# Row softmax of logits plus a clipped relative-position bias

A Trainium2 kernel in Tile, and a series of changes to it. Each change is traced through the code, then its result is given.

Each of the 128 partitions owns 264 consecutive rows of 2112 logits, and the rows pass through four buffers `X[0]` to `X[3]`, six at a time, with three rows in the first and last group. The sync queue loads, the vector engine adds the bias and takes the negated row maximum, the scalar engine computes the exponential with its row sum and later issues the stores, and the vector engine scales by the reciprocal sum in between. The bias of all rows of a partition is one sliding table in the PSUM tile `M`; `strip` copies the window needed by 24 rows into `F`, and `part` picks each row's 2112 columns from it. Hand-written semaphores order everything, among them `ld` and `st` per buffer for the DMAs, `added`, `expd` and `scaled` between the engines, and `inv` and `dve` for the vector engine's own writes. The vector, scalar and sync queues each run their own ten-trip loop, with a tail for the last rows.

## The reference

~~~python
import numpy as np
def setup_inputs():
    B, H, S = (2, 8, 2112)
    max_rel = 16
    return {'logits': np.random.randn(B, H, S, S).astype(np.float32), 'rel_bias': np.random.randn(H, 2 * max_rel + 1).astype(np.float32)}
def reference(logits, rel_bias):
    B, H, S, _ = logits.shape
    max_rel = 16
    pos = np.arange(S)
    rel = pos[:, None] - pos[None, :]
    rel_clipped = np.clip(rel, -max_rel, max_rel) + max_rel
    bias = rel_bias[:, rel_clipped].copy()
    logits = logits + bias[None, :, :, :]
    logits = logits - logits.max(axis=-1, keepdims=True)
    exp = np.exp(logits)
    return (exp / exp.sum(axis=-1, keepdims=True)).astype(np.float32)
import numpy as _np_drawn
_drawn = setup_inputs
def setup_inputs():
    _np_drawn.random.seed(92544728)
    return _drawn()
~~~

## The kernel

This version passes the check below.

~~~python
from contextlib import ExitStack
import concourse.bass as bass
import concourse.tile as tile
from concourse import bass_utils, mybir
from concourse._compat import with_exitstack
FP32 = mybir.dt.float32
I32 = mybir.dt.int32
EXP = mybir.ActivationFunctionType.Exp
ALU = mybir.AluOpType
ENG = mybir.EngineType
@with_exitstack
def kernel_body(
    ctx: ExitStack,
    tc: tile.TileContext,
    logits: bass.AP,
    rel_bias: bass.AP,
    out: bass.AP,
):
    nc = tc.nc
    P = 128
    B, H, S, S2 = logits.shape
    assert S == S2
    MR = 16
    W = 2 * MR + 1
    ROWS = B * H * S // P
    PB = S // ROWS
    assert ROWS * P == B * H * S and PB * ROWS == S and PB == H == 8
    R = 6
    NBUF = 4
    STEP = R * NBUF
    HALF = R // 2
    N = (ROWS - 2 * HALF) // R + 2
    LOOP = (N - 2) // NBUF * STEP
    assert ROWS == (N - 2) * R + 2 * HALF and N % NBUF == 1
    MW = S + ROWS - 1
    FW = S + STEP - 1
    BIG = 3.0e38
    io = ctx.enter_context(tc.tile_pool(name="io", bufs=1))
    X = [io.tile([P, R * S], FP32, tag=f"X{b}", name=f"X{b}") for b in range(NBUF)]
    F = io.tile([P, FW], FP32, tag="F", name="F")
    rbS = io.tile([P, W], FP32, tag="rbS", name="rbS")
    nmax = io.tile([P, STEP], FP32, tag="nmax", name="nmax")
    tot = io.tile([P, STEP], FP32, tag="tot", name="tot")
    rec = io.tile([P, STEP], FP32, tag="rec", name="rec")
    ip = io.tile([P, 3, PB], I32, tag="ip", name="ip")
    ps = ctx.enter_context(tc.tile_pool(name="ps", bufs=1, space=bass.MemoryType.PSUM))
    M = ps.tile([P, 4096], FP32, tag="M", name="M")
    def view(t, offset, dims):
        return bass.AP(tensor=t.tensor, offset=t.offset + offset, ap=[[list(t.ap[0])[0], P]] + dims)
    def rows(t, j, n):
        return bass.AP(tensor=t.tensor, offset=t.offset + j * S, ap=[[ROWS * S, P], [1, n * S]])
    with tc.tile_critical(no_gpsimd_drain=True):
        ld = [nc.alloc_semaphore(f"ld{b}") for b in range(NBUF)]
        st = [nc.alloc_semaphore(f"st{b}") for b in range(NBUF)]
        added = nc.alloc_semaphore("added")
        expd = nc.alloc_semaphore("expd")
        scaled = nc.alloc_semaphore("scaled")
        inv = nc.alloc_semaphore("inv")
        rb = nc.alloc_semaphore("rb")
        idx = nc.alloc_semaphore("idx")
        dve = nc.alloc_semaphore("dve")
        landed = tc.alloc_semaphore("landed")
        def take(eng, sem, n):
            eng.wait_ge(sem, n).then_inc(sem, -n)
        def load(j, b, n=R):
            nc.sync.dma_start(out=X[b][:, 0 : n * S], in_=rows(logits, j, n)).then_inc(ld[b], 16)
        def store(j, b, n=R, sem=None):
            take(nc.scalar, scaled, n)
            nc.scalar.dma_start(out=rows(out, j, n), in_=X[b][:, 0 : n * S]).then_inc(sem or st[b], 16)
        v = nc.vector
        done = [0]
        def then(ins):
            done[0] += 1
            ins.then_inc(dve, 1)
        def settle():
            v.wait_ge(dve, done[0])
        then(v.memset(F[:, 0 : H * W], 0.0))
        nc.scalar.wait_ge(dve, 1)
        nc.scalar.dma_start(
            out=bass.AP(tensor=F.tensor, offset=F.offset, ap=[[PB * list(F.ap[0])[0], P // PB], [1, H * W]]),
            in_=bass.AP(
                tensor=rel_bias.tensor, offset=rel_bias.offset, ap=[[0, P // PB], [1, H * W]]
            ),
        ).then_inc(rb, 16)
        load(0, 0, HALF)
        for n in range(1, NBUF - 1):
            load(HALF + (n - 1) * R, n)
        load(HALF + (NBUF - 2) * R, NBUF - 1)
        nc.gpsimd.iota(ip[:, 0], pattern=[[0, PB]], base=0, channel_multiplier=1).then_inc(idx, 1)
        nc.gpsimd.iota(ip[:, 2], pattern=[[1, PB]], base=0, channel_multiplier=0).then_inc(idx, 1)
        SC = H * W
        mask = [F[:, SC + i * PB : SC + (i + 1) * PB] for i in range(9)]
        dp, dh, eq, hm, gt, le, lt, ra, rz = mask
        Q = 32
        RB, RT, RC, RW = [SC + 9 * PB + 2 * Q * i for i in range(4)]
        then(v.memset(F[:, RB : RB + 2 * Q], 0.0))
        v.wait_ge(idx, 2)
        then(v.tensor_scalar(out=ip[:, 1], in0=ip[:, 0], scalar1=3, scalar2=7,
                             op0=ALU.logical_shift_right, op1=ALU.bitwise_and))
        settle()
        then(v.tensor_tensor(out=dh, in0=ip[:, 1], in1=ip[:, 2], op=ALU.subtract))
        then(v.tensor_scalar(out=ip[:, 0], in0=ip[:, 0], scalar1=7, scalar2=None, op0=ALU.bitwise_and))
        settle()
        then(v.tensor_tensor(out=dp, in0=ip[:, 0], in1=ip[:, 2], op=ALU.subtract))
        then(v.tensor_scalar(out=hm, in0=dh, scalar1=0.0, scalar2=None, op0=ALU.is_equal))
        settle()
        for m, op in ((eq, ALU.is_equal), (gt, ALU.is_gt), (le, ALU.is_le), (lt, ALU.is_lt)):
            then(v.tensor_scalar(out=m, in0=dp, scalar1=0.0, scalar2=None, op0=op))
        v.wait_ge(rb, 16)
        settle()
        then(v.tensor_tensor(
            out=view(F, 0, [[W, H], [1, W]]), in0=view(F, 0, [[W, H], [1, W]]),
            in1=view(F, SC + 3 * PB, [[1, H], [0, W]]), op=ALU.mult))
        settle()
        then(v.tensor_reduce(out=F[:, RB : RB + W], in_=view(F, 0, [[1, W], [W, H]]),
                             axis=mybir.AxisListType.X, op=ALU.add))
        settle()
        then(v.transpose(out=F[:, RT : RT + 2 * Q], in_=F[:, RB : RB + 2 * Q]))
        settle()
        then(v.tensor_copy(out=view(F, RC, [[Q, 2], [PB, Q // PB], [1, PB]]),
                           in_=view(F, RT, [[Q, 2], [PB, Q // PB], [0, PB]])))
        settle()
        then(v.transpose(out=F[:, RW : RW + 2 * Q], in_=F[:, RC : RC + 2 * Q]))
        settle()
        then(v.tensor_copy(out=rbS[:, :], in_=F[:, RW : RW + W]))
        settle()
        low, high = rbS[:, W - 1 : W], rbS[:, 0:1]
        then(v.tensor_scalar(out=ra, in0=gt, scalar1=low, scalar2=None, op0=ALU.mult))
        then(v.tensor_scalar(out=rz, in0=gt, scalar1=low, scalar2=None, op0=ALU.mult))
        then(v.tensor_tensor(
            out=view(F, 0, [[W, PB], [1, W]]), in0=view(F, SC + 2 * PB, [[1, PB], [0, W]]),
            in1=view(rbS, W - 1, [[0, PB], [-1, W]]), op=ALU.mult))
        settle()
        then(v.scalar_tensor_tensor(out=ra, in0=le, scalar=high, in1=ra, op0=ALU.mult, op1=ALU.add))
        then(v.scalar_tensor_tensor(out=rz, in0=lt, scalar=high, in1=rz, op0=ALU.mult, op1=ALU.add))
        settle()
        U = HALF + ROWS - 1 - MR
        then(v.tensor_tensor(
            out=view(M, U, [[ROWS, PB], [1, W]]), in0=view(F, 0, [[W, PB], [1, W]]),
            in1=view(F, SC + 8 * PB, [[1, PB], [0, W]]), op=ALU.add))
        then(v.tensor_copy(out=view(M, U + W, [[ROWS, PB], [1, ROWS - W]]),
                           in_=view(F, SC + 7 * PB, [[1, PB], [0, ROWS - W]])))
        then(v.tensor_copy(out=M[:, 0:U], in_=low.to_broadcast([P, U])))
        then(v.tensor_copy(out=M[:, U + PB * ROWS : HALF + MW], in_=high.to_broadcast([P, HALF + MW - U - PB * ROWS])))
        settle()
        def strip(j):
            v.tensor_copy(out=F[:, :], in_=M[:, bass.ds(HALF + ROWS - STEP - j, FW)]).then_inc(dve, 1)
        def add(b, bias, n=R):
            take(v, ld[b], 16)
            for r in range(n):
                x = X[b][:, r * S : (r + 1) * S]
                v.tensor_tensor_reduce(
                    out=x, in0=x, in1=bias(r), scale=-1.0, scalar=BIG,
                    op0=ALU.add, op1=ALU.min, accum_out=nmax[:, b * R + r : b * R + r + 1],
                ).then_inc(added, 1)
        def part(r0):
            return lambda r: F[:, STEP - 1 - r0 - r : STEP - 1 - r0 - r + S]
        def exps(b, n=R):
            for r in range(n):
                x = X[b][:, r * S : (r + 1) * S]
                take(nc.scalar, added, 1)
                nc.scalar.activation(
                    out=x, in_=x, func=EXP, scale=-1.0, bias=nmax[:, b * R + r : b * R + r + 1],
                    accum_out=tot[:, b * R + r : b * R + r + 1],
                ).then_inc(expd, 1)
        def scale(b, n=R):
            for r0 in range(0, n, HALF):
                c = b * R + r0
                take(v, expd, HALF)
                v.reciprocal(out=rec[:, c : c + HALF], in_=tot[:, c : c + HALF]).then_inc(inv, 1)
                take(v, inv, 1)
                for r in range(r0, r0 + HALF):
                    x = X[b][:, r * S : (r + 1) * S]
                    v.tensor_scalar_mul(out=x, in0=x, scalar1=rec[:, b * R + r : b * R + r + 1]).then_inc(scaled, 1)
        v.sem_inc(dve, -done[0])
        add(0, lambda r: M[:, HALF + ROWS - 1 - r : HALF + ROWS - 1 - r + S], HALF)
        strip(HALF)
        scale(0, HALF)
        with nc.Fori(HALF, HALF + LOOP - STEP + 1, STEP, engines=[ENG.DVE]) as j:
            take(v, dve, 1)
            for i in range(NBUF):
                add((i + 1) % NBUF, part(i * R))
                scale((i + 1) % NBUF)
            strip(j + STEP)
        take(v, dve, 1)
        for i in range(NBUF):
            n = R if i < NBUF - 1 else HALF
            add((i + 1) % NBUF, part(i * R), n)
            scale((i + 1) % NBUF, n)
        exps(0, HALF)
        store(0, 0, HALF)
        with nc.Fori(HALF, HALF + LOOP - STEP + 1, STEP, engines=[ENG.Activation]) as j:
            for i in range(NBUF):
                exps((i + 1) % NBUF)
                store(j + i * R, (i + 1) % NBUF)
        for i in range(NBUF):
            n = R if i < NBUF - 1 else HALF
            exps((i + 1) % NBUF, n)
            store(HALF + LOOP + i * R, (i + 1) % NBUF, n, None if i < NBUF - 1 else landed)
        first = HALF + (NBUF - 1) * R
        with nc.Fori(first, first + LOOP - STEP + 1, STEP, engines=[ENG.SP]) as j:
            for b in range(NBUF):
                take(nc.sync, st[b], 16)
                load(j + b * R, b)
        take(nc.sync, st[0], 16)
        load(ROWS - HALF, 0, HALF)
        for b in range(1, NBUF):
            take(nc.sync, st[b], 16)
    nc.sync.wait_ge(landed, nc.sync.to_reg(16), synchronizes=[nc.sync.lower_ap(out)])
_INS = ['logits', 'rel_bias']
_OUTS = [((2, 8, 2112, 2112), 'float32')]
def kernel(**inputs):
    import numpy as _np
    import concourse.bacc as _bacc
    import concourse.tile as _tile
    from concourse import mybir as _mybir
    from concourse.bass_utils import run_bass_kernel_spmd as _run
    nc = _bacc.Bacc("TRN2", target_bir_lowering=False, num_devices=1)
    arrays, args = {}, []
    for name in _INS:
        a = _np.ascontiguousarray(inputs[name])
        if a.dtype.kind in "iu":
            a = a.astype(_np.int64)
        arrays[f"in_{name}_dram"] = a
        args.append(nc.dram_tensor(f"in_{name}_dram", a.shape, _mybir.dt.from_np(a.dtype), kind="ExternalInput").ap())
    for i, (shape, dtype) in enumerate(_OUTS):
        dt = _mybir.dt.from_np(_np.dtype(dtype))
        args.append(nc.dram_tensor(f"out_{i}_dram", shape, dt, kind="ExternalOutput").ap())
    with _tile.TileContext(nc) as tc:
        kernel_body(tc, *args)
    r = _run(nc, [arrays], core_ids=[0])
    got = tuple(r.results[0][f"out_{i}_dram"] for i in range(len(_OUTS)))
    return got[0]
~~~

## The check

Each version is built for the chip and then run in the instruction-level simulator with its race detector on. The run must end, and the outputs must be finite and agree with the reference within bounds. A version can fail by a data race (a PSUM bank conflict among them), a semaphore race, a deadlock, NaN or inf, wrong values, a read of memory that it has not written, or a refusal by the build. The simulator fills memory that was never written with NaN and refuses most reads of bytes that still belong to an earlier tile. Tile gives a tile its slot at its first write; tiles of one tag take their slots in the order in which the code first writes them, while other ready work may be reordered; a deadlock over slots is found when the kernel is built.

## Change 1, to the kernel above

~~~diff
--- before.py
+++ after.py
@@ -35,6 +35,7 @@
     MW = S + ROWS - 1
     FW = S + STEP - 1
     BIG = 3.0e38
+    LOW, PAD = 32, 2560
     io = ctx.enter_context(tc.tile_pool(name="io", bufs=1))
     X = [io.tile([P, R * S], FP32, tag=f"X{b}", name=f"X{b}") for b in range(NBUF)]
     F = io.tile([P, FW], FP32, tag="F", name="F")
@@ -59,6 +60,7 @@
         rb = nc.alloc_semaphore("rb")
         idx = nc.alloc_semaphore("idx")
         dve = nc.alloc_semaphore("dve")
+        even = nc.alloc_semaphore("even")
         landed = tc.alloc_semaphore("landed")
         def take(eng, sem, n):
             eng.wait_ge(sem, n).then_inc(sem, -n)
@@ -83,8 +85,16 @@
             ),
         ).then_inc(rb, 16)
         load(0, 0, HALF)
+        pad = X[NBUF - 1]
+        nc.sync.dma_start(
+            out=bass.AP(tensor=pad.tensor, offset=pad.offset + LOW * list(pad.ap[0])[0],
+                        ap=[[4 * list(pad.ap[0])[0], 15], [1, PAD]]),
+            in_=bass.AP(tensor=logits.tensor, offset=logits.offset + (LOW * ROWS + HALF + (NBUF - 2) * R) * S,
+                        ap=[[4 * ROWS * S, 15], [1, PAD]]),
+        ).then_inc(even, 16)
         for n in range(1, NBUF - 1):
             load(HALF + (n - 1) * R, n)
+        take(nc.sync, even, 16)
         load(HALF + (NBUF - 2) * R, NBUF - 1)
         nc.gpsimd.iota(ip[:, 0], pattern=[[0, PB]], base=0, channel_multiplier=1).then_inc(idx, 1)
         nc.gpsimd.iota(ip[:, 2], pattern=[[1, PB]], base=0, channel_multiplier=0).then_inc(idx, 1)
@@ -134,17 +144,17 @@
         then(v.scalar_tensor_tensor(out=ra, in0=le, scalar=high, in1=ra, op0=ALU.mult, op1=ALU.add))
         then(v.scalar_tensor_tensor(out=rz, in0=lt, scalar=high, in1=rz, op0=ALU.mult, op1=ALU.add))
         settle()
-        U = HALF + ROWS - 1 - MR
+        U = ROWS - 1 - MR
         then(v.tensor_tensor(
             out=view(M, U, [[ROWS, PB], [1, W]]), in0=view(F, 0, [[W, PB], [1, W]]),
             in1=view(F, SC + 8 * PB, [[1, PB], [0, W]]), op=ALU.add))
         then(v.tensor_copy(out=view(M, U + W, [[ROWS, PB], [1, ROWS - W]]),
                            in_=view(F, SC + 7 * PB, [[1, PB], [0, ROWS - W]])))
         then(v.tensor_copy(out=M[:, 0:U], in_=low.to_broadcast([P, U])))
-        then(v.tensor_copy(out=M[:, U + PB * ROWS : HALF + MW], in_=high.to_broadcast([P, HALF + MW - U - PB * ROWS])))
+        then(v.tensor_copy(out=M[:, U + PB * ROWS : MW], in_=high.to_broadcast([P, MW - U - PB * ROWS])))
         settle()
         def strip(j):
-            v.tensor_copy(out=F[:, :], in_=M[:, bass.ds(HALF + ROWS - STEP - j, FW)]).then_inc(dve, 1)
+            v.tensor_copy(out=F[:, :], in_=M[:, bass.ds(ROWS - STEP - j, FW)]).then_inc(dve, 1)
         def add(b, bias, n=R):
             take(v, ld[b], 16)
             for r in range(n):
@@ -173,19 +183,19 @@
                     x = X[b][:, r * S : (r + 1) * S]
                     v.tensor_scalar_mul(out=x, in0=x, scalar1=rec[:, b * R + r : b * R + r + 1]).then_inc(scaled, 1)
         v.sem_inc(dve, -done[0])
-        add(0, lambda r: M[:, HALF + ROWS - 1 - r : HALF + ROWS - 1 - r + S], HALF)
-        strip(HALF)
+        add(0, lambda r: M[:, ROWS - 1 - r : ROWS - 1 - r + S], HALF)
         scale(0, HALF)
         with nc.Fori(HALF, HALF + LOOP - STEP + 1, STEP, engines=[ENG.DVE]) as j:
+            strip(j)
             take(v, dve, 1)
             for i in range(NBUF):
                 add((i + 1) % NBUF, part(i * R))
                 scale((i + 1) % NBUF)
-            strip(j + STEP)
+        strip(ROWS - STEP)
         take(v, dve, 1)
         for i in range(NBUF):
             n = R if i < NBUF - 1 else HALF
-            add((i + 1) % NBUF, part(i * R), n)
+            add((i + 1) % NBUF, part(HALF + i * R), n)
             scale((i + 1) % NBUF, n)
         exps(0, HALF)
         store(0, 0, HALF)
~~~

The change shifts the table in `M` down by `HALF` columns, issues `strip` at the loop's head and once after it, and adds an early 15-partition DMA into `X[3]` guarded by `even`. Two things are to be checked: whether every `M` and `F` offset still selects the bias of its row, and whether the early DMA has landed before the full load of `X[3]` is issued.

With `U = ROWS - 1 - MR` = 247, column t of `M` holds relative position 264·pb + 263 − t, pb being the partition's block in its head, so row j needs its window to start at 263 − j. The first `add` starts at 263 − r. `strip(j)` starts at 240 − j and `part(i * R)` at 23 − 6i − r, which sum to 263 − (j + 6i + r). After the loop `strip(ROWS - STEP)` starts at 0 and `part(HALF + i * R)` at 20 − 6i − r, which is what row 243 + 6i + r needs. The writes cover 0 to 2375, where the reads end.

Each `strip` after the first trip follows `scale(0)`, whose `take(v, expd, HALF)` pair implies that every earlier `add` finished with `F`. Eleven strips meet eleven takes of `dve`.

The early DMA raises `even` by 16, and sync waits for 16 before `load(15, 3)`. By the Trainium skill's "DMA: Bandwidth & Descriptors", the full count means the data has landed. The load then rewrites all 12672 columns.

Verdict: it passes the check.

Result: the version passed the check.

## Change 2, to the kernel above

~~~diff
--- before.py
+++ after.py
@@ -35,6 +35,7 @@
     MW = S + ROWS - 1
     FW = S + STEP - 1
     BIG = 3.0e38
+    LOW, PAD = 32, 2560
     io = ctx.enter_context(tc.tile_pool(name="io", bufs=1))
     X = [io.tile([P, R * S], FP32, tag=f"X{b}", name=f"X{b}") for b in range(NBUF)]
     F = io.tile([P, FW], FP32, tag="F", name="F")
@@ -59,6 +60,7 @@
         rb = nc.alloc_semaphore("rb")
         idx = nc.alloc_semaphore("idx")
         dve = nc.alloc_semaphore("dve")
+        even = nc.alloc_semaphore("even")
         landed = tc.alloc_semaphore("landed")
         def take(eng, sem, n):
             eng.wait_ge(sem, n).then_inc(sem, -n)
@@ -83,8 +85,16 @@
             ),
         ).then_inc(rb, 16)
         load(0, 0, HALF)
+        pad = X[NBUF - 1]
+        nc.sync.dma_start(
+            out=bass.AP(tensor=pad.tensor, offset=pad.offset + LOW * list(pad.ap[0])[0],
+                        ap=[[4 * list(pad.ap[0])[0], 15], [1, PAD]]),
+            in_=bass.AP(tensor=logits.tensor, offset=logits.offset + (LOW * ROWS + HALF + (NBUF - 2) * R) * S,
+                        ap=[[4 * ROWS * S, 15], [1, PAD]]),
+        ).then_inc(even, 16)
         for n in range(1, NBUF - 1):
             load(HALF + (n - 1) * R, n)
+        take(nc.sync, even, 16)
         load(HALF + (NBUF - 2) * R, NBUF - 1)
         nc.gpsimd.iota(ip[:, 0], pattern=[[0, PB]], base=0, channel_multiplier=1).then_inc(idx, 1)
         nc.gpsimd.iota(ip[:, 2], pattern=[[1, PB]], base=0, channel_multiplier=0).then_inc(idx, 1)
~~~

The change adds a DMA that writes 2560 columns of `X[NBUF - 1]` on 15 partitions, and makes the sync queue take `even` before the full load of that buffer. Two things are to be checked: whether the DMA's source and destination patterns stay inside `logits` and `X[NBUF - 1]`, and whether its writes are ordered before those of the full load.

The destination starts at partition `LOW` = 32 and takes fifteen partitions in steps of four, ending at partition 88, and takes columns 0 to 2559 of the 12672 in `X[3]`. The source starts at row 32·264 + 15 and steps 4·264 rows; its last run starts at row 88·264 + 15 = 23247 and its 2560 elements end in row 23248. `logits` has 33792 rows of 2112. Both patterns stay inside their tensors, and each destination element is named once.

The DMA raises `even` by 16. Sync issues the loads of `X[1]` and `X[2]`, then executes `take(nc.sync, even, 16)`, then issues `load(15, 3)`. The Trainium skill's "DMA: Bandwidth & Descriptors" says that a shared queue does not order two DMAs, but that the full count of 16 means the first has landed, so this wait orders the two writes. The load covers all 128 partitions and all columns. It alone feeds `ld[3]` here, so `take(v, ld[b], 16)` cannot pass on the early data.

Verdict: it passes the check.

Result: the version passed the check.

## Change 3, on top of change 2

~~~diff
--- before.py
+++ after.py
@@ -144,7 +144,7 @@
         then(v.scalar_tensor_tensor(out=ra, in0=le, scalar=high, in1=ra, op0=ALU.mult, op1=ALU.add))
         then(v.scalar_tensor_tensor(out=rz, in0=lt, scalar=high, in1=rz, op0=ALU.mult, op1=ALU.add))
         settle()
-        U = HALF + ROWS - 1 - MR
+        U = ROWS - 1 - MR
         then(v.tensor_tensor(
             out=view(M, U, [[ROWS, PB], [1, W]]), in0=view(F, 0, [[W, PB], [1, W]]),
             in1=view(F, SC + 8 * PB, [[1, PB], [0, W]]), op=ALU.add))
~~~

The change drops `HALF` from `U`, the column of `M` at which the band of the bias table begins, and leaves the other expressions over `M` as they were. Two things are to be checked: whether the columns read by the first `add` and by `strip` match where the band is now written, and whether the writes still cover `M` from 0 to `HALF + MW`.

The band is written by `view(M, U, [[ROWS, PB], [1, W]])`, now from `U` = 264 − 1 − 16 = 247. Column t of `M` therefore holds the bias of relative position 264·pb + 263 − t, clipped, where pb is the partition's block in its head. The first `add` reads from `HALF + ROWS - 1 - r` = 266 − r. `strip` starts at 243 − j and `part` adds 23 − r0 − r, so every other row also starts at 266 minus its index. Row j at column k thus receives the entry of relative position 264·pb + j − k − 3.

That entry differs from the right one for relative positions −15 to 18, so a position of 0 receives the bias of −3. The error touches only these diagonals, so the softmax's normalisation does not cancel it.

The writes cover 0 to 247, 247 to 2359 and 2359 to `HALF + MW` = 2378, and the reads end at 2378. No unwritten column is read, and the output is finite but wrong around every row's diagonal.

Verdict: it gives wrong values.

Result: the version gave wrong values.

~~~text
output 0 (2, 8, 2112, 2112): relative error 2.331e-01 (under 2e-2 is asked for); farthest at (0, 3, 130, 123): 0.031373023986816406 for 0.24640317261219025
~~~

## Change 4, to the kernel above

~~~diff
--- before.py
+++ after.py
@@ -180,8 +180,9 @@
             take(v, dve, 1)
             for i in range(NBUF):
                 add((i + 1) % NBUF, part(i * R))
+                if i == NBUF - 1:
+                    strip(j + STEP)
                 scale((i + 1) % NBUF)
-            strip(j + STEP)
         take(v, dve, 1)
         for i in range(NBUF):
             n = R if i < NBUF - 1 else HALF
~~~

The change moves `strip(j + STEP)` in the vector loop from after the last `scale` to between the last `add` and that `scale`. Two things are to be checked: whether the last `add` has finished reading `F` before `strip` overwrites it, and whether each increment of `dve` by `strip` is still matched by one `take` before `F` is read.

In the trip's last step, i = 3, `add(0, part(18))` issues six `tensor_tensor_reduce` instructions that read `F` from columns 5, 4, 3, 2, 1 and 0. Each raises `added` on completion, and `added` is taken by the scalar engine in `exps`. `strip(j + STEP)` then overwrites all 2135 columns of `F`. The vector queue's last wait before it is `take(v, ld[b], 16)` at the head of the `add`, which concerns the load of `X[0]`; the `take(v, expd, HALF)` waits before that cover `X[3]` and earlier rows. The wait that would imply the six reads are finished is in `scale(0)`, now behind the `strip`.

Program order alone does not stand in for it: the Trainium skill's "VectorE: DVE Perf Modes" describes the drain as a start-to-start gap and not a data-visibility fence. The write of `F` is unordered against the first of these reads, the one from column 5.

The counts of `dve` do balance: one `strip` before the loop and ten inside meet ten takes inside and one after. The first trip already contains the race on `F`.

Verdict: it fails with a data race.

Result: the version failed with a data race.

~~~text
RaceCondition: Single-core race (core 0)
WRITE(F_62) without proper synchronization with prior op READ(F_62) which is DVE instruction #98, but this WRITE is only synchronized with DVE instructions through #94.
Prior Instruction I-199 : DVE TENSOR_TENSOR_REDUCE_ADD_MIN out=[dt.float32@X0_58_set:[[12672, 128], [1, 2112]], dt.float32@nmax_64_set:[[24, 128], [1, 1]]] in=[dt.float32@X0_58_set:[[12672, 128], [1, 2112]], dt.float32@F_62_set+5:[[2135, 128], [1, 2112]], 300000000000000000000000000000000000000, -1] isa_opcode=174 verify=True op_name=TENSOR_TENSOR_REDUCE_ADD_MIN rd1_en=True subdim=0 shape=CustomDveShape.TTSS imm2=0.0 row=1 perf_max=0 stateful=False 
Current Instruction I-205 : DVE TensorCopy out=[dt.float32@F_62_set:[[2135, 128], [1, 2135]]] in=[dt.float32@M_71_set:R[DVE_tmp_477][[4096, 128], [1, 2135]]]  update:S[dve]++1
~~~

## Change 5, on top of change 2

~~~diff
--- before.py
+++ after.py
@@ -183,10 +183,10 @@
                     x = X[b][:, r * S : (r + 1) * S]
                     v.tensor_scalar_mul(out=x, in0=x, scalar1=rec[:, b * R + r : b * R + r + 1]).then_inc(scaled, 1)
         v.sem_inc(dve, -done[0])
-        add(0, lambda r: M[:, HALF + ROWS - 1 - r : HALF + ROWS - 1 - r + S], HALF)
-        strip(HALF)
+        add(0, lambda r: M[:, ROWS - 1 - r : ROWS - 1 - r + S], HALF)
         scale(0, HALF)
         with nc.Fori(HALF, HALF + LOOP - STEP + 1, STEP, engines=[ENG.DVE]) as j:
+            strip(j)
             take(v, dve, 1)
             for i in range(NBUF):
                 add((i + 1) % NBUF, part(i * R))
~~~

The change removes `HALF` from the columns of `M` read by the first `add`, and replaces `strip(HALF)` before the loop with `strip(j)` at the loop's head, keeping `strip(j + STEP)` at its end. Two things are to be checked: whether the first `add` reads the columns its rows need, and whether each `take` of `dve` waits for the `strip` that fills `F`.

`U` is still `HALF + ROWS - 1 - MR` = 250, so row r needs columns of `M` from 266 − r. The first `add` now reads from 263 − r, which is the window of row r + 3. Rows 0 to 2 of each partition receive the wrong bias, a fault that appears only when finished outputs are compared.

In the first trip `strip(j)` raises `dve` to 1 and `take(v, dve, 1)` brings it back to 0. The adds follow, and `strip(j + STEP)` at the trip's end writes `F` and raises `dve` again. The second trip opens with `strip(j)`, which writes the same 2135 columns of `F`, and the `take` stands after it. The vector queue has executed no wait on `dve` between the two copies, so the second write of `F` is unordered against the first.

The next `take` can also pass on the earlier copy's count: twenty strips meet eleven takes. Both copies carry the same columns of `M`, so this overlap alone would leave the same bytes, but the check refuses it, during the run and before outputs are compared.

Verdict: it fails with a data race.

Result: the version failed with a data race.

~~~text
RaceCondition: Single-core race (core 0)
WRITE(F_62) without proper synchronization with prior op WRITE(F_62) which is DVE instruction #118, but this WRITE is only synchronized with DVE instructions through #114.
Prior Instruction I-219 : DVE TensorCopy out=[dt.float32@F_62_set:[[2135, 128], [1, 2135]]] in=[dt.float32@M_71_set:R[DVE_tmp_487][[4096, 128], [1, 2135]]]  update:S[dve]++1
Current Instruction I-141 : DVE TensorCopy out=[dt.float32@F_62_set:[[2135, 128], [1, 2135]]] in=[dt.float32@M_71_set:R[DVE_tmp_477][[4096, 128], [1, 2135]]]  update:S[dve]++1
~~~

## Change 6, on top of change 2

~~~diff
--- before.py
+++ after.py
@@ -84,7 +84,7 @@
                 tensor=rel_bias.tensor, offset=rel_bias.offset, ap=[[0, P // PB], [1, H * W]]
             ),
         ).then_inc(rb, 16)
-        load(0, 0, HALF)
+        load(0, 0)
         pad = X[NBUF - 1]
         nc.sync.dma_start(
             out=bass.AP(tensor=pad.tensor, offset=pad.offset + LOW * list(pad.ap[0])[0],
~~~

The change makes the first load into `X[0]` bring `R` rows per partition in place of `HALF`. Two things are to be checked: whether the additional rows in `X[0]` are replaced by a later load before any `add`, `exps` or `store` uses them, and whether the load still gives `ld[0]` exactly the count that the first `add` takes.

`load(0, 0)` now writes `X[0][:, 0 : 12672]` with rows 0 to 5 of each partition's 264, all inside `logits`. The first `add`, `exps(0, HALF)`, `scale(0, HALF)` and `store(0, 0, HALF)` each use n = 3, so they touch columns 0 to 6335 only. Rows 3 to 5 lie in the upper half. The sync loop's first trip executes `take(nc.sync, st[b], 16)` for b = 0 and then `load(21, 0)`, which rewrites all six rows before the next `add` on `X[0]`. That store waits for three counts of `scaled`, which follow the `add` that took `ld[0]`, so the first load has landed long before the second is issued. Rows 3 to 5 still reach the output through `X[1]`.

A load is one DMA with `.then_inc(ld[b], 16)` whatever its n. The first `add` executes `take(v, ld[b], 16)` once, so `ld[0]` goes from 16 back to 0. Over the whole kernel `ld[0]` receives twelve loads, the first, ten in the loop and `load(ROWS - HALF, 0, HALF)`, against twelve takes.

Verdict: it passes the check.

Result: the version passed the check.

## Change 7, on top of change 2

~~~diff
--- before.py
+++ after.py
@@ -93,9 +93,9 @@
                         ap=[[4 * ROWS * S, 15], [1, PAD]]),
         ).then_inc(even, 16)
         for n in range(1, NBUF - 1):
-            load(HALF + (n - 1) * R, n)
+            load(n * R, n)
         take(nc.sync, even, 16)
-        load(HALF + (NBUF - 2) * R, NBUF - 1)
+        load((NBUF - 1) * R, NBUF - 1)
         nc.gpsimd.iota(ip[:, 0], pattern=[[0, PB]], base=0, channel_multiplier=1).then_inc(idx, 1)
         nc.gpsimd.iota(ip[:, 2], pattern=[[1, PB]], base=0, channel_multiplier=0).then_inc(idx, 1)
         SC = H * W
~~~

The change moves the starting rows of the initial loads into `X[1]` to `X[3]` to `n * R`, with the load into `X[0]` still `HALF` rows long. Two things are to be checked: whether the rows in each buffer match the bias from `part` and the rows `store` writes, and whether the initial loads and the SP loop's loads together cover every row once.

The initial loads now put rows 6 to 11 in `X[1]`, 12 to 17 in `X[2]` and 18 to 23 in `X[3]`, while `X[0]` holds rows 0 to 2. In the vector loop's first trip j is `HALF` = 3, and `F` was filled by `strip(HALF)`, so `add(1, part(0))` adds the bias of rows 3 to 8. The scalar loop's `store(j + i * R, (i + 1) % NBUF)` then writes `X[1]` to output rows 3 to 8. Output row 3 is therefore the softmax of logits row 6 with row 3's bias. `X[2]` and `X[3]` carry the same shift of three into rows 9 to 14 and 15 to 20.

The sync loop starts at `first` = 3 + 18 = 21 with `X[0]`. Rows 3 to 5 are in no load, and rows 21 to 23 come in twice, through `X[3]` and `X[0]`. From row 21 on, loads, bias and stores agree.

Every load still raises its `ld` by 16, so all waits pass and the run ends. Eighteen of each partition's 264 output rows are wrong.

Verdict: it gives wrong values.

Result: the version gave wrong values.

~~~text
output 0 (2, 8, 2112, 2112): relative error 2.913e-01 (under 2e-2 is asked for); farthest at (1, 3, 12, 5): 0.123786062002182 for 0.004588188137859106
~~~
